# A change to a kernel

A Trainium2 kernel in Tile for eight cores. Each change is traced through the code before it is run; then its result is given, and at the end why.

## The inputs

From the reference program:

~~~python
D_MODEL = 1024
BATCH = 1
SEQ = 1024
DEPTH = 1
HEAD_DIM = 64
ATTN_HEADS = D_MODEL // 2 // HEAD_DIM
RWKV_HEADS = D_MODEL // 2 // HEAD_DIM
ATTN_WIDTH = ATTN_HEADS * HEAD_DIM
RWKV_WIDTH = RWKV_HEADS * HEAD_DIM
ATTN_BRANCHES = ((128, 1), (512, 4), (2048, 16))
DECAY_LORA = 64
AAA_LORA = 64
GATE_LORA = 128
RWKV_PROJ = 3 * RWKV_WIDTH + DECAY_LORA + AAA_LORA + GATE_LORA
IN_PROJ = 3 * ATTN_WIDTH + RWKV_PROJ
D_FF = 4 * D_MODEL
NORM_EPS = 1e-6
GN_EPS = HEAD_DIM * 1e-5
NEG_INF = -1e30
kernel_name = 'hybrid_dilated_attn_rwkv7_encoder'
_first_inputs = setup_float32
~~~

The reference program's inputs, by name, type and shape, before any split over the cores:

~~~text
x: bfloat16 [1, 1024, 1024]
ln1_g: bfloat16 [1, 1024]
w_in: bfloat16 [1, 1024, 3328]
q_norm_g: bfloat16 [1, 64]
k_norm_g: bfloat16 [1, 64]
tshift_prev: bfloat16 [1, 1792]
tshift_next: bfloat16 [1, 1792]
rwkv_w0: bfloat16 [1, 2, 512]
rwkv_w2: bfloat16 [1, 2, 64, 512]
rwkv_a0: bfloat16 [1, 2, 512]
rwkv_a2: bfloat16 [1, 2, 64, 512]
rwkv_g2: bfloat16 [1, 128, 512]
rwkv_k_k: bfloat16 [1, 512]
rwkv_k_a: bfloat16 [1, 512]
rwkv_r_k: bfloat16 [1, 8, 64]
rwkv_gn_w: bfloat16 [1, 512]
rwkv_gn_b: bfloat16 [1, 512]
w_out: bfloat16 [1, 1024, 1024]
ln2_g: bfloat16 [1, 1024]
w_up: bfloat16 [1, 1024, 4096]
w_down: bfloat16 [1, 4096, 1024]
~~~

## The kernel

This version passes the check below. Parts that the changes do not touch are left out, as marked.

~~~python
import numpy as np
import ml_dtypes
import concourse.bass as bass
import concourse.tile as tile
from concourse import mybir
from concourse.kernels.custom_comms.mesh import tile_mesh_allgather_device, tile_mesh_alltoall_device
DT = mybir.dt
BF, F32 = DT.bfloat16, DT.float32
AF = mybir.ActivationFunctionType
ALU = mybir.AluOpType
AX = mybir.AxisListType
GROUPS = [list(range(8))]
ALL = ("core_a", "core_b", "hbm")
DECAY = float(np.exp(-0.5))
W = 144
NEG = -1e30
def input_shard_spec():
    return {
        "rwkv_w0": (None, None, ALL),
        "rwkv_w2": (None, None, None, ALL),
        "rwkv_a0": (None, None, ALL),
        "rwkv_a2": (None, None, None, ALL),
# ... lines 23 to 29 left out
def _bf(a):
    return np.ascontiguousarray(np.asarray(a, np.float32)).astype(ml_dtypes.bfloat16)
def _tables():
    i64 = np.arange(64)
# ... lines 34 to 42 left out
    same = (s // 64) == (u // 64)
# ... lines 44 to 63 left out
    L = np.where(Cn > 0, np.log(np.maximum(Cn, 1)), NEG)
    edge = np.ones((8, 2))
    edge[0, 0] = edge[7, 1] = 0
    slopes = 2.0 ** -np.arange(1, 9, dtype=np.float32)
    return _bf(cb), _bf(edge), _bf(L[None] - slopes[:, None, None] * D[None])
def kernel(tc, ins, outs):
    from contextlib import ExitStack
    nc = tc.nc
    V, S, G, PE = nc.vector, nc.scalar, nc.gpsimd, nc.tensor
# ... lines 73 to 77 left out
    NOSYNC = mybir.DependencyInfo(mybir.DependencyClass.NoSync, mybir.DependencyReason.DATA)
    SYNC = mybir.DependencyInfo(mybir.DependencyClass.Sync, mybir.DependencyReason.DATA)
    def after(m, q, kind=NOSYNC):
        tc.add_manual_dep(m.ins, q.ins.name, kind, reason="order")
        return m
    last_pe = [None]
    def phases(*groups):
        prev = []
        for g in groups:
            dr = None
            if prev:
                dr = PE.drain()
                for q in prev:
                    after(dr, q)
            cur = []
            for th in g:
                m = th()
                last_pe[0] = m
                if dr is not None:
                    after(m, dr)
                cur.append(m)
            prev = cur
    H = (slice(0, 64), slice(64, 128))
    al = slice(0, 128)
    with ExitStack() as st:
# ... lines 103 to 108 left out
        pk = st.enter_context(tc.psum_pool(name="pk", bufs=4))
        def bk(name, shape=(128, 512), dt=F32):
            return pk.tile(list(shape), dt, name=name, tag="bk")
        def pa(tag, name, shape, dt=F32):
            return pk.tile(list(shape), dt, name=name, tag=tag, bufs=1)
        cb = cp.tile([128, cb_np.shape[1]], BF, name="cb")
        nc.scalar.dma_start(out=cb[:, 0:128], in_=cb_d[:, 0:128])
        xv = ins["x"][0].rearrange("(j p) d -> p j d", p=128)
        xt = [ep.tile([128, 1024], BF, name=f"x{j}") for j in range(8)]
        nc.scalar.dma_start(out=xt[0][:], in_=xv[:, 0, :])
        g1 = cp.tile([128, 16], BF, name="g1")
        nc.scalar.dma_start(out=g1[:, 0:8], in_=ins["ln1_g"][0].rearrange("(k p) -> p k", p=128))
        cols = cp.tile([128, 16], BF, name="cols")
        V.memset(cols[:], 0.0)
        tsv = (ins["tshift_prev"][0], ins["tshift_next"][0])
        colL = cp.tile([128, 4], BF, name="colL")
        for i in range(2):
            nc.scalar.dma_start(out=colL[:, 2 * i:2 * i + 2], in_=tsv[i][1536:1792].rearrange("(a p) -> p a", p=128))
        wi = wp.tile([128, 8, 640], BF, name="wi", tag="wi")
# ... lines 128 to 130 left out
        x_sb = cp.tile([128, 1024], BF, name="x_sb")
        nc.sync.dma_start(out=x_sb[:], in_=ins["x"][0][bass.ds(pid * 128, 128)])
        xe = ep.tile([2, 1024], BF, name="xe")
        em = ep.tile([2, 1], BF, name="em")
# ... lines 135 to 137 left out
        def hcol(dst, base):
            return nc.sync.dma_start(out=wi[:, :, dst:dst + 64], in_=wv[:, :, bass.ds(pid * 64 + base, 64)])
        for j in (1, 2, 3):
            nc.sync.dma_start(out=xt[j][:], in_=xv[:, j, :])
# ... lines 142 to 148 left out
        w2a = cp.tile([64, 2, 64], BF, name="w2a")
        w0r = cp.tile([1, 128], BF, name="w0r")
        a2t = cp.tile([128, 2, 64], BF, name="a2t")
# ... lines 152 to 158 left out
        bias = ma.tile([128, 2240], BF, name="bias")
# ... lines 160 to 166 left out
        eps = cp.tile([128, 4], F32, name="eps")
# ... lines 168 to 170 left out
        colf = cp.tile([128, 16], F32, name="colf")
        c0 = cp.tile([128, 4], F32, name="c0")
        diag = cp.tile([128, 4, 3, 128], BF, name="diag")
        last_sig = [None]
        def act_l(m):
            if last_sig[0] is not None:
                after(m, last_sig[0])
            return m
        def rsqrt(out, in_, tmp, scale, e):
            n = out.shape[0]
            act_l(S.activation(tmp, in_, AF.Ln, bias=eps[0:n, e:e + 1], scale=scale))
            return act_l(S.activation(out, tmp, AF.Exp, scale=-0.5))
        def shift_cols(a, b, V):
            for i in range(2):
# ... lines 185 to 195 left out
        E = mybir.EngineType
        man = ExitStack()
        man.enter_context(tc.manual_schedule(engines={E.PE, E.Activation, E.DVE, E.Pool}))
        NE = "natural_log_exp_and_others"
        g1f = ep.tile([128, 8], F32, name="g1f")
        ss = ep.tile([128, 3, 2], F32, name="ss")
        V.memset(ss[:, 0, :], 1.0)
        hl = ep.tile([128, 2, 2], BF, name="hl")
        mine = ep.tile([128, 258], BF, name="mine")
        lora = ma.tile([128, 8, 258], BF, name="lora", tag="lora")
        junk = ep.tile([128, 1024], BF, name="junk")
        junkE = ep.tile([2, 1024], F32, name="junkE")
        xTo = ep.tile([128, 8, 130], BF, name="xTo")
        xT = wp.tile([128, 8, 1024], BF, name="xT", tag="xT")
        rstdB = ma.tile([128, 1024], F32, name="rstdB")
        tags = ("so", "sx", "pT", "op")
        tp_ = [[bk(f"tp0{i}", (128, 2, 512), BF) for i in range(4)], None]
        def xtr(j):
            if j == 4:
                tp_[1] = [pa(tags[i], f"tp1{i}", (128, 2, 512), BF) for i in range(4)]
            for k in range(8):
                PE.transpose(tp_[j // 4][k // 2][:, k % 2, 128 * (j % 4):128 * (j % 4) + 128], xt[j][:, 128 * k:128 * k + 128], ident)
        def xev(half):
            for k in range(8):
                o = xT[:, k, 512 * half:512 + 512 * half]
                i = tp_[half][k // 2][:, k % 2, :]
                if k % 3 == 2:
                    S.activation(o, i, AF.Copy, scale=g1f[:, k:k + 1])
                else:
                    V.tensor_scalar(out=o, in0=i, scalar1=g1f[:, k:k + 1], scalar2=None, op0=ALU.mult)
        V.tensor_copy(g1f[:], g1[:, 0:8])
        S.activation(junk[:], x_sb[:], AF.Square, accum_out=ss[:, 0, 0:1])
        tpo = pa("so", "tpo", (128, 8, 128), BF)
        tpe = pa("sx", "tpe", (128, 8, 2), BF)
        xtr(0)
        for k in range(8):
# ... lines 232 to 244 left out
        shift_cols(0, 2, V)
        lps = pa("pT", "lps", (128, 2, 130))
        rbo = pa("op", "rbo", (128, 130))
        for a in range(2):
            for k in range(8):
# ... lines 250 to 256 left out
        rbS = ep.tile([128, 130], F32, name="rbS")
        S.copy(rbS[:], rbo[:])
        uL = ep.tile([128, 2, 130], BF, name="uL")
        V.tensor_tensor(out=uL[:], in0=lps[:], in1=rbS[:].unsqueeze(1).to_broadcast([128, 2, 130]), op=ALU.mult)
        xtr(1)
        lsh = pa("sx", "lsh", (128, 2, 128))
        for a in range(2):
            for i, o in ((0, 1), (1, 0), (2, 2)):
# ... lines 265 to 271 left out
        after(nc.sync.dma_start(out=cb[:, 128:], in_=cb_d[:, 128:]), msg, SYNC)
        after(hcol(512, 0), msg, SYNC)
        after(hcol(576, 512), msg, SYNC)
        after(nc.sync.dma_start(out=bias[:], in_=b_d[bass.ds(pid, 1)].rearrange("a p f -> (a p) f")), msg, SYNC)
# ... lines 276 to 278 left out
        g2t = cp.tile([128, 64], BF, name="g2t")
        G.dma_start(out=g2t[:], in_=ins["rwkv_g2"][0])
        gnb = cp.tile([128, 2, 64], BF, name="gnb")
# ... lines 282 to 290 left out
        def proj(c, name, hh, tag=None):
            ps = pa(tag, f"{name}{hh}", (128, 512)) if tag else bk(f"{name}{hh}")
            for k in range(8):
                PE.matmul(ps[:], wi[:, k, c:c + 128], xT[:, k, 512 * hh:512 + 512 * hh], start=(k == 0), stop=(k == 7))
            return ps
        U = {}
        def evac_u(g, ps, hh):
            V.tensor_tensor(out=U[g][:, 1 + 512 * hh:513 + 512 * hh], in0=ps[:], in1=rstdB[:, 512 * hh:512 + 512 * hh], op=ALU.mult)
        def proj_u(g, c, hh, tag=None):
            if hh == 0:
                U[g] = ma.tile([128, 1026], BF, name=f"U{g}")
                V.memset(U[g][:, 0:1], 0.0)
                V.memset(U[g][:, 1025:1026], 0.0)
            return proj(c, f"pj{g}", hh, tag)
        pj20 = proj_u(2, 256, 0)
        rb = [bk("rb0", (128, 4, 128)), bk("rb1", (128, 4, 128))]
# ... lines 307 to 315 left out
        oneka = cp.tile([128, 1], F32, name="oneka")
        V.tensor_scalar(out=oneka[:], in0=colf[:, 10:11], scalar1=-1.0, scalar2=1.0, op0=ALU.mult, op1=ALU.add)
        def shift(g, rows, name, M=128):
            ts = [bk(f"{name}{hh}") for hh in range(2)]
            for hh in range(2):
                for i, o in ((0, 1), (1, 0), (2, 2)):
                    PE.matmul(ts[hh][0:M, :], diag[rows, g, i, 0:M], U[g][rows, o + 512 * hh:o + 512 * hh + 512], start=(i == 0), stop=(i == 2))
            return ts
        hv = lambda t, q: t[:, 512 * q:512 * q + 512]
        zp = [pa("so", "zp0", (128, 512)), pa("sx", "zp1", (128, 512))]
        for q in range(2):
            z0 = PE.matmul(zp[q][:], ones[0:1, :], w0r[:].unsqueeze(1).to_broadcast([1, 4, 128]), start=True, stop=False, skip_group_check=True)
        sig = ma.tile([128, 8, 128], BF, name="sig", tag="sig")
        af = ma.tile([128, 1024], BF, name="af", tag="af")
        for q in range(2):
            for b in range(4):
                zm = PE.matmul(zp[q][:, 128 * b:128 * b + 128], lora[0:64, 4 * q + b, 0:128], w2a[:].rearrange("p d c -> p (d c)"), start=False, stop=(b == 3), skip_group_check=True)
            S.activation(sig[:, 4 * q:4 * q + 4, :].rearrange("p b c -> p (b c)"), zp[q][:], AF.Sigmoid)
        ap_ = [pa("pT", "ap0", (128, 512)), pa("op", "ap1", (128, 512))]
        for q in range(2):
            PE.matmul(ap_[q][:], a2t[64:128].rearrange("p d c -> p (d c)"), lora[64:128, 4 * q:4 * q + 4, 0:128], start=True, stop=True)
# ... lines 337 to 340 left out
        S.preload_act_table_set("natural_log_exp_and_others")
        li = [pa("so", "li0", (128, 512)), pa("sx", "li1", (128, 512))]
        le = [pa("pT", "le0", (128, 512)), pa("op", "le1", (128, 512))]
        for lp, w in ((li, 0), (le, 1)):
            for q in range(2):
# ... lines 346 to 349 left out
        kr = ma.tile([128, 1024], BF, name="kr", tag="kr")
        sq = ma.tile([64, 1024], BF, name="sq", tag="sq")
        ff = ma.tile([128, 1024], BF, name="ff", tag="ff")
        kt = ma.tile([128, 1024], BF, name="kt")
# ... lines 354 to 357 left out
        eL = ma.tile([128, 1024], BF, name="eL", tag="eL")
        eN = ma.tile([128, 1024], BF, name="eN", tag="eN")
        eP = ma.tile([128, 1024], BF, name="eP", tag="eP")
        eh = ma.tile([128, 16], F32, name="eh")
# ... lines 362 to 376 left out
        rnt = ma.tile([128, 8], F32, name="rnt")
        rnc = ma.tile([128, 8], BF, name="rnc")
        rsqrt(rnc[:], sk[:], rnt[:], 1.0, 1)
        pj31 = proj_u(3, 384, 1, "sx")
        rk_ = [bk("rk0", (128, 4, 128)), bk("rk1", (128, 4, 128))]
        for b in range(8):
# ... lines 383 to 386 left out
        AR = ma.tile([128, 16, 2, 64], BF, name="AR")
        kk = ma.tile([128, 1024], BF, name="kk", tag="bA")
        bb = ma.tile([128, 1024], BF, name="bb", tag="bB")
        be = ma.tile([128, 16, 64], BF, name="be")
        ka = ma.tile([128, 16, 64], BF, name="ka")
        rkt = ma.tile([128, 1024], BF, name="rkt")
# ... lines 393 to 403 left out
        def prod(name, lhs, rhs, n=64, c0_=0, add=None):
            h = 512 // n
            ts = [bk(f"{name}_{i}", [128, h, n]) for i in range(2)]
            def mm(i, d, c):
                cc = c0_ + i * h + c
                r = []
                ext = add is not None and i == 1
                r.append(lambda: PE.matmul(ts[i][H[d], c, :], lhs(d, cc), rhs(d, cc), start=True, stop=not ext))
                if ext:
                    r.append(lambda: PE.matmul(ts[i][H[d], c, :], ident[H[d], H[d]], add(d, cc), start=False, stop=True))
                return r
            A = [f for c in range(h) for i, d in ((0, 0), (1, 1)) for f in mm(i, d, c)]
            B = [f for c in range(h) for i, d in ((0, 1), (1, 0)) for f in mm(i, d, c)]
            return ts, A, B
        def tprod(name, src):
            ts = [bk(f"{name}_{i}", [128, 8, 64], BF) for i in range(2)]
            def mm(i, d, c):
                return lambda: PE.transpose(ts[i][H[d], c, :], src(d, 8 * i + c), ident[H[d], H[d]])
            return ts, [mm(i, d, c) for c in range(8) for i, d in ((0, 0), (1, 1))], [mm(i, d, c) for c in range(8) for i, d in ((0, 1), (1, 0))]
        def go(*ps):
            phases([f for p in ps for f in p[1]], [f for p in ps for f in p[2]])
            return [p[0] for p in ps]
        def vcopy(dst, ts, h=8):
            V.tensor_copy(dst[:, 0:h, :], ts[0][:])
            S.copy(dst[:, h:2 * h, :], ts[1][:])
        V2 = ma.tile([128, 16, 64], BF, name="V2")
        Ab = mp.tile([128, 16, 128], BF, name="Ab")
        Ak = ma.tile([128, 16, 128], BF, name="Ak", tag="lora")
        RR = mp.tile([128, 16, 2, 64], BF, name="RR")
        bt = ma.tile([128, 16, 64], BF, name="bt", tag="af")
        kT_ = ma.tile([128, 16, 64], BF, name="kT_", tag="eP")
        Bm = ma.tile([128, 16, 64], BF, name="Bm", tag="sig")
        TT = ma.tile([128, 16, 64], BF, name="TT0", tag="eN")
        qraw = ma.tile([128, 1024], F32, name="qraw")
        rS = mp.tile([128, 1024], BF, name="rS")
        gt = mp.tile([128, 8, 64], BF, name="gt")
        e2 = ma.tile([128, 16], F32, name="e2")
        cat = cp.tile([128, 1024], BF, name="cat")
# ... lines 442 to 449 left out
        def qkevac(q, ps):
            V.tensor_tensor(out=hv(qraw, q), in0=ps[:], in1=rstdB[:, 512 * q:512 + 512 * q], op=ALU.mult)
        wo = wp.tile([128, 8, 1024], BF, name="wo")
        wuA = [wp.tile([128, 8, 512], BF, name=f"wu{q}") for q in range(5)]
        wuv = ins["w_up"][0].rearrange("(k p) n -> p k n", p=128)
        after(nc.sync.dma_start(out=wo[0:64], in_=ins["w_out"][0, 0:512].rearrange("(r p) n -> p r n", p=64)), zm, SYNC)
        after(nc.sync.dma_start(out=wo[64:128], in_=ins["w_out"][0, 512:1024].rearrange("(r p) n -> p r n", p=64)), zm, SYNC)
# ... lines 457 to 459 left out
        qsq = tp.tile([128, 1024], BF, name="qsq")
        qrn = tp.tile([128, 1024], F32, name="qrn")
        qT = tp.tile([64, 4, 256], BF, name="qT")
        kT = tp.tile([64, 4, 256], BF, name="kT")
        vown = tp.tile([128, 8, 64], BF, name="vown")
        voth = tp.tile([72, 8, 2, 64], BF, name="voth")
        qkg = cp.tile([64, 3], F32, name="qkg")
# ... lines 467 to 471 left out
        S.activation(hv(qsq, 1), hv(qraw, 1), AF.Square)
        V.tensor_tensor(out=Ab[:, 0:8, 0:64], in0=abt[0][:], in1=mAh(0), op=ALU.mult)
        V.tensor_tensor(out=Bm[:, 0:8, :], in0=bmt[0][:], in1=mB, op=ALU.mult)
        V.tensor_tensor(out=Ab[:, 8:16, 0:64], in0=abt[1][:], in1=mAh(0), op=ALU.mult)
        V.tensor_tensor(out=Bm[:, 8:16, :], in0=bmt[1][:], in1=mB, op=ALU.mult)
        r_ps = [pa("pT", "r_ps0", (128, 512)), pa("sx", "r_ps1", (128, 512))]
        wb = [r_ps[1]]
        def warm(n):
            for _ in range(n):
                PE.matmul(wb[-1][:, 256:512], ident, cb[:, 320:576], start=True, stop=True)
        warm(6)
        sqk = [pa("so", "sqk0", (128, 512)), pa("op", "sqk1", (128, 512))]
        for q in range(2):
            for i, o in ((0, 1), (1, 0), (2, 2)):
                PE.matmul(r_ps[q][:], diag[H[0], 2, i, :], U[2][H[0], o + 512 * q:o + 512 * q + 512], start=(i == 0), stop=(i == 2))
            S.copy(hv(rS, q), r_ps[q][:])
            G.tensor_tensor(out=AR[:, cq(q), 1, :], in0=c8(hv(rS, q)), in1=c8(hv(eL, q)), op=ALU.mult)
            PE.matmul(sqk[q][:], onesbd, hv(qsq, q), start=True, stop=True)
        for q in range(2):
            G.tensor_tensor(out=hv(rkt, q), in0=hv(rS, q), in1=hv(kt, q), op=ALU.mult)
            rsqrt(hv(qrn, q), sqk[q][:], hv(qrn, q), 1.0 / 64, 0)
        V.tensor_copy(qkg[:, 0:2], cols[0:64, 12:14])
        V.tensor_scalar(out=qkg[:, 2:3], in0=qkg[:, 0:1], scalar1=qkg[:, 1:2], scalar2=0.125, op0=ALU.mult, op1=ALU.mult)
        def qkT(hh):
            pv = lambda a, b: a.rearrange("p (s r) -> p s r", r=4)[b, 128 * hh:128 * hh + 128, :]
            o = lambda t: t[:, :, 128 * hh:128 * hh + 128].rearrange("p r s -> p s r")
            V.tensor_tensor(out=o(kT), in0=pv(qraw, H[1]), in1=pv(qrn, H[1]), op=ALU.mult)
            V.scalar_tensor_tensor(out=o(qT), in0=pv(qraw, H[0]), scalar=qkg[:, 2:3], in1=pv(qrn, H[0]), op0=ALU.mult, op1=ALU.mult)
        t5 = wp.tile([128, 8, 640], BF, name="wu5", tag="wi")
        nc.sync.dma_start(out=t5[:, :, 0:512], in_=wuv[:, :, 2560:3072])
        t67 = wp.tile([128, 8, 1024], BF, name="wu67", tag="xT")
        nc.sync.dma_start(out=t67[:], in_=wuv[:, :, 3072:4096])
        wu.extend([lambda k, q: t5[:, k, 128 * q:128 * q + 128], lambda k, q: t67[:, k, 128 * q:128 * q + 128], lambda k, q: t67[:, k, 512 + 128 * q:640 + 128 * q]])
        def ev_tr(ts, dst):
            V.tensor_copy(dst[:, 0:8, :], ts[0][:])
            S.copy(dst[:, 8:16, :], ts[1][:])
        def p_ak(q):
            return prod(f"ak{q}", lambda d, c: ka[H[d], c, :], ARr, n=128, c0_=8 * q)
        def ev_ak(q, ts):
            for i in range(2):
                o = Ak[:, 8 * q + 4 * i:8 * q + 4 * i + 4, :]
                S.copy(o, ts[i][:])
                G.tensor_tensor(out=o, in0=o, in1=mA, op=ALU.mult)
        vcS = mp.tile([128, 8, 64], BF, name="vcS")
        def v_mm():
            vc = pa("op", "vc", (128, 8, 64))
            for b in range(8):
                for i, o in ((0, 1), (1, 0), (2, 2)):
                    PE.matmul(vc[:, b, :], U[3][0:64, o + 128 * b:o + 128 * b + 128], diag[0:64, 3, i, 0:64], start=(i == 0), stop=(i == 2))
            return vc
        def v_ev(vc):
            S.copy(vcS[:], vc[:])
            for d in range(2):
                for u in range(2):
                    G.tensor_copy(V2[H[d], u:16:2, :], vcS[H[u], :, :])
        gw = {}
        def gate0():
            bon_ps = pa("op", "bon", (128, 8))
            for b in range(8):
                PE.matmul(bon_ps[:, b:b + 1], rkt[:, 128 * b:128 * b + 128], cols[:, 11:12], start=True, stop=True)
            gw["bon"] = mp.tile([128, 8], F32, name="bon")
            V.tensor_copy(gw["bon"][:], bon_ps[:])
        def gate2():
            pre = mp.tile([128, 8, 64], F32, name="pre")
            G.tensor_tensor(out=pre[:], in0=vcS[:], in1=gw["bon"][:].unsqueeze(2).to_broadcast([128, 8, 64]), op=ALU.mult)
            gw[0] = gwg = mp.tile([128, 8, 64], BF, name="gwg")
            G.tensor_tensor(out=gwg[:], in0=gt[:], in1=gnb[:, 0:1, :].to_broadcast([128, 8, 64]), op=ALU.mult)
            gw[1] = preb = mp.tile([128, 8, 64], BF, name="preb")
            G.tensor_tensor(out=preb[:], in0=pre[:], in1=gnb[:, 1:2, :].to_broadcast([128, 8, 64]), op=ALU.add)
            G.tensor_tensor(out=preb[:], in0=preb[:], in1=gt[:], op=ALU.mult)
        b_own = bias[:, 0:512].rearrange("p (h f) -> p h f", h=2)
        b_oth = bias[:, 512:2240].rearrange("p (h d f) -> p h d f", h=2, d=6)
        lsum = tp.tile([128, 8], F32, name="lsum")
        on = tp.tile([128, 8, 64], BF, name="on")
        W_, banks = {}, {}
        others = lambda r: [q for q in range(4) if q != r]
        def scores(i):
            banks[i] = sx = pa("sx", f"sx{i}", [128, 512])
            if i == 8:
                return
            r, h = divmod(i, 2)
            lo_ = 0 if h == 0 else 112
            so = pa("so", f"so{i}", [128, 512])
            wb.append(so)
            qq = qT[:, r, 128 * h:128 * h + 128]
            PE.matmul(so[:, 0:256], qq, kT[:, r, :], start=True, stop=True)
            for u, q in enumerate(others(r)):
                PE.matmul(sx[:, W * u:W * u + W], qq, kT[:, q, lo_:lo_ + W], start=True, stop=True)
            W_["s", i] = so, sx
        def softmax(i):
            r, h = divmod(i, 2)
            so, sx = W_["s", i]
            sb = t2.tile([128, 688], F32, name=f"sb{i}", tag="sb")
            mx = t2.tile([128, 3], F32, name=f"mx{i}", tag="mx")
            V.tensor_tensor_reduce(out=sb[:, 0:256], in0=so[:, 0:256], in1=b_own[:, h, :], scale=1.0, scalar=-3e38, op0=ALU.add, op1=ALU.max, accum_out=mx[:, 0:1])
            W_["sb", i] = sb, mx
        def softmax2(i):
            r, h = divmod(i, 2)
            so, sx = W_["s", i]
            sb, mx = W_["sb", i]
            V.tensor_tensor_reduce(out=sb[:, 256:688], in0=sx[:, 0:432], in1=b_oth[:, h, 3 - r:6 - r, :].rearrange("p d f -> p (d f)"), scale=1.0, scalar=-3e38, op0=ALU.add, op1=ALU.max, accum_out=mx[:, 1:2])
            V.tensor_scalar(out=mx[:, 2:3], in0=mx[:, 0:1], scalar1=mx[:, 1:2], scalar2=-1.0, op0=ALU.max, op1=ALU.mult)
        def sexp(i):
            sb, mx = W_["sb", i]
            pe_ = t2.tile([128, 688], BF, name=f"pe{i}", tag="pe")
            act_l(S.activation(pe_[:], sb[:], AF.Exp, bias=mx[:, 2:3], accum_out=lsum[:, i:i + 1]))
            W_["pe", i] = pe_
        def ptr(i, u):
            pe_ = W_["pe", i]
            if u == 0:
                W_["pT", i] = pa("pT", f"pT{i}", [128, 8, 128], BF)
                for b in range(2):
                    PE.transpose(W_["pT", i][:, b, :], pe_[:, 128 * b:128 * b + 128], ident)
            for b in ((0, 1), (2, 3, 4, 5))[u]:
                PE.transpose(W_["pT", i][0:72, 2 + b, :], pe_[:, 256 + 72 * b:256 + 72 * b + 72], ident)
        def ptev(i):
            pT = W_["pT", i]
            pts = t2.tile([128, 8, 128], BF, name=f"pts{i}", tag="pts")
            S.copy(pts[:, 0:2, :], pT[:, 0:2, :])
            V.tensor_copy(pts[0:72, 2:8, :], pT[0:72, 2:8, :])
            W_["pts", i] = pts
        def pv_(i):
            r, h = divmod(i, 2)
            pts = W_["pts", i]
            op_ = banks[i + 1][:, 432:496]
            for b in range(2):
                PE.matmul(op_, pts[:, b, :], vown[:, 2 * r + b, :], start=(b == 0), stop=False)
            for b in range(6):
                PE.matmul(op_, pts[0:72, 2 + b, :], voth[:, 2 * others(r)[b // 2] + h, b % 2, :], start=False, stop=(b == 5))
        def onev(i):
            op_ = banks[i + 1][:, 432:496]
            rl = t2.tile([128, 1], F32, name=f"rl{i}", tag="rl")
            V.reciprocal(rl[:], lsum[:, i:i + 1])
            S.activation(on[:, i, :], op_, AF.Copy, scale=rl[:])
        def o_tr(h):
            oT_ = W_["oT", h] = pa("pT", f"oT{h}", [128, 4, 128], BF)
            for r in range(4):
                PE.transpose(oT_[0:64, r, :], on[:, 2 * r + h, :], ident)
        def o_ev(h):
            V.tensor_copy(cat[0:64, 512 * h:512 * h + 512].rearrange("c (p r) -> c r p", r=4), W_["oT", h][0:64, :, :])
        V.memset(e2[:], 0.0)
        def tt(lev):
            oT, Pk = TT, Pn
            return prod(f"tt{lev}", Pk, lambda d, c: oT[H[d], c, :])
        def ttev(lev, ts):
            t = ma.tile([128, 16, 64], BF, name=f"TT{lev + 1}", tag=("eL", "eN")[lev % 2])
            for u in range(2):
                V.tensor_tensor(out=t[:, 8 * u:8 * u + 8, :], in0=ts[u][:], in1=TT[:, 8 * u:8 * u + 8, :], op=ALU.add)
            return t
        def newP(lev):
            return ma.tile([128, 16, 64], BF, name=f"P{lev}", tag=("bA", "bB")[lev % 2])
        def evPT(lev, ts):
            t = mp.tile([128, 16, 64], BF, name=f"PT{lev}", tag="PT", bufs=2)
            S.copy(t[:, 0:8, :], ts[0][:])
            V.tensor_copy(t[:, 8:16, :], ts[1][:])
            return lambda d, c: t[H[d], c, :]
        of = lambda t: lambda d, c: t[H[d], c, :]
        tsP, tsT = go(prod("p0", Pt, Pn), prod("pt0", Pn, Pt))
        P = newP(0)
        vcopy(P[:], tsP)
        V.tensor_tensor(out=TT[:], in0=i2.unsqueeze(1).to_broadcast([128, 16, 64]), in1=Ab[:, :, 0:64], op=ALU.subtract)
        Pt = evPT(0, tsT)
        Pn = of(P)
        gps_ = pa("sx", "g_ps", (128, 8, 64))
        for b in range(8):
            PE.matmul(gps_[:, b, :], lora[:, b, 128:256], g2t[:], start=True, stop=True)
        S.copy(gt[:], gps_[:])
        vo_ps = pa("pT", "vo", [128, 8, 64], BF)
        vx_ps = pa("so", "vx", [72, 16, 64], BF)
        uv = U[3][64:128, 1:1025].rearrange("p (s r) -> p s r", r=4)
        for r in range(4):
            for h in range(2):
                i = 2 * r + h
                PE.transpose(vo_ps[:, i, :], uv[:, 128 * h:128 * h + 128, r], ident[64:128, 64:128])
                for b in range(2):
                    s0_ = (0 if h == 0 else 112) + 72 * b
                    PE.transpose(vx_ps[:, 2 * i + b, :], uv[:, s0_:s0_ + 72, r], ident[64:128, 64:128])
        S.copy(vown[:], vo_ps[:])
        qkT(0)
        p_bt = lambda: tprod("trbt", be_)
        p_kt = lambda: tprod("trkt", lambda d, c: ka[H[d], c, :])
        second = [lambda: [prod("pt1", Pn, Pt), tprod("trat", at_)], lambda: [prod("pt2", Pn, Pt), p_ak(0)],
                  lambda: [prod("pt3", Pn, Pt), p_ak(1)], lambda: [p_bt(), p_kt()]]
        for lev in range(5):
            i = lev - 1
            nxt = prod(f"p{lev + 1}", Pt, Pn) if lev < 4 else prod("akv", lambda d, c: Ak[H[d], c, 0:64], lambda d, c: V2[H[d], c, :])
            tsTT, tsP = go(tt(lev), nxt)
            if lev > 1:
                ptr(i - 1, 0)
                ptr(i - 1, 1)
            TT = ttev(lev, tsTT)
            if lev == 4:
                S.copy(RR[:, 0:8, 1, :], tsP[0][:])
                S.copy(RR[:, 8:16, 1, :], tsP[1][:])
                ptev(i - 1)
                scores(i)
                pv_(i - 1)
                softmax(i)
                softmax2(i)
                onev(i - 1)
                sexp(i)
                (tsr,) = go(prod("ar", be_, lambda d, c: AR[H[d], c, 1, :]))
                V.tensor_tensor(out=Ab[:, 0:8, 64:128], in0=tsr[0][:], in1=mAh(1), op=ALU.mult)
                S.copy(Ab[:, 8:16, 64:128], tsr[1][:])
                G.tensor_tensor(out=Ab[:, 8:16, 64:128], in0=Ab[:, 8:16, 64:128], in1=mAh(1), op=ALU.mult)
                break
            P = newP(lev + 1)
            S.copy(P[:, 0:8, :], tsP[0][:])
            S.copy(P[:, 8:16, :], tsP[1][:])
            tsA, tsB = go(*second[lev]())
            if lev > 1:
                ptev(i - 1)
            if i >= 0:
                scores(i)
            if lev == 0:
                vc = v_mm()
            if lev > 1:
                pv_(i - 1)
            if lev < 3:
                Pt = evPT(lev + 1, tsA)
            Pn = of(P)
            if lev == 0:
                ev_tr(tsB, RR[:, :, 0, :])
                v_ev(vc)
                V.tensor_copy(voth[:].rearrange("p a c b -> p (a c) b"), vx_ps[:])
                qkT(1)
            elif lev < 3:
                ev_ak(lev - 1, tsB)
            else:
                ev_tr(tsA, bt[:])
                ev_tr(tsB, kT_[:])
            if i >= 0:
                softmax(i)
                softmax2(i)
            if lev > 1:
                onev(i - 1)
            if i >= 0:
                sexp(i)
                warm(1)
        V.tensor_tensor(out=e2[0:64, 0:15], in0=eh[0:64, 0:15], in1=eh[0:64, 1:16], op=ALU.mult)
        V.tensor_tensor(out=e2[64:128, 1:16], in0=eh[64:128, 1:16], in1=eh[64:128, 0:15], op=ALU.mult)
        Xn = mp.tile([128, 16, 128], BF, name="Xn")
        tsx = go(*[prod(f"x{q}", lambda d, c: TT[H[d], c, :], lambda d, c: RR[H[d], c].rearrange("p a t -> p (a t)"), n=128, c0_=8 * q) for q in range(2)])
        ptr(3, 0)
        ptr(3, 1)
        for q in range(2):
            V.tensor_scalar_mul(Xn[:, 8 * q:8 * q + 4, :], tsx[q][0][:], -1.0)
            S.activation(Xn[:, 8 * q + 4:8 * q + 8, :], tsx[q][1][:], AF.Copy, scale=-1.0)
        ptev(3)
        scores(4)
        MT = ma.tile([128, 16, 64], BF, name="MT", tag="sq")
        (ts,) = go(prod("mt", lambda d, c: Xn[H[d], c, 0:64], lambda d, c: bt[H[d], c, :]))
        for u in range(2):
            V.tensor_tensor(out=MT[:, 8 * u:8 * u + 8, :], in0=ts[u][:], in1=i2.unsqueeze(1).to_broadcast([128, 8, 64]), op=ALU.add)
        gps = [bk(f"gps{i}", [128, 8, 64]) for i in range(2)]
        opened = {}
        def into(key, *a, **kw):
            m = PE.matmul(*a, start=key not in opened, skip_group_check=True, **kw)
            if key in opened:
                after(m, opened[key])
            else:
                opened[key] = m
            return m
        def gmm(i, d, c):
            o = gps[i][H[d], c, :]
            cc = 8 * i + c
            if cc == (15 if d == 0 else 0):
                return []
            stop = cc == (0 if d == 0 else 15)
            return [lambda: into(("g", i, d), o, kT_[H[d], cc, :], V2[H[d], cc, :], stop=False),
                    lambda: into(("g", i, d), o, bt[H[d], cc, :], Xn[H[d], cc, 64:128], stop=stop)]
        phases([f for c in range(8) for i, d in ((0, 0), (1, 1)) for f in gmm(i, d, c)],
               [f for c in range(8) for i, d in ((0, 1), (1, 0)) for f in gmm(i, d, c)])
        pv_(3)
        softmax(4)
        softmax2(4)
        onev(3)
        sexp(4)
        Hs = ma.tile([128, 16, 64], BF, name="Hs", tag="ff")
        V.memset(Hs[0:64, 0, :], 0.0)
        V.memset(Hs[64:128, 15, :], 0.0)
        QT = ma.tile([128, 16, 64], BF, name="QT", tag="kr")
        def ymm(u):
            for c in (2 * u, 2 * u + 1):
                o = W_["yp"][64 * (c % 2):64 * (c % 2) + 64, c // 2, :]
                into(("y", c % 2), o, Ak[:, c, 64:128], V2[:, c, :], stop=False)
                into(("y", c % 2), o, Ab[:, c, 64:128], Xn[:, c, 64:128], stop=False)
        from functools import partial as F
        T0, T1, TE = (lambda i: F(ptr, i, 0)), (lambda i: F(ptr, i, 1)), (lambda i: F(ptev, i))
        SC, SA, SB, PV, ON, Y = [(lambda fn: lambda i: F(fn, i))(fn) for fn in (scores, softmax, softmax2, pv_, onev, ymm)]
        def q_mm(u):
            if u == 0:
                W_["q"] = prod("qt", lambda d, c: Xn[H[d], c, 0:64], lambda d, c: Ab[H[d], c, 64:128])
                phases(W_["q"][1])
            else:
                phases([], W_["q"][2])
        def q_ev(u):
            V.tensor_tensor(out=QT[:, 8 * u:8 * u + 8, :], in0=W_["q"][0][u][:], in1=AR[:, 8 * u:8 * u + 8, 1, :], op=ALU.add)
            if u:
                W_["yp"] = bk("yp", [128, 8, 64])
        SE, WM = (lambda i: F(sexp, i)), F(warm, 1)
        steps = [[T0(4), T1(4)], [TE(4), SC(5), F(gate0)], [SA(5), F(q_mm, 0), WM], [PV(4), SB(5), ON(4), SE(5)], [F(q_mm, 1), WM, F(gate2)],
                 [T0(5), F(q_ev, 0)], [T1(5), F(q_ev, 1), Y(0)], [TE(5), SC(6), Y(1)], [SA(6), PV(5)], [SB(6), ON(5), SE(6), Y(2), Y(3)],
                 [T0(6), Y(4)], [T1(6), TE(6), SC(7)], [SA(7), PV(6)], [SB(7), ON(6), SE(7), F(o_tr, 0), Y(5)], [T0(7), F(o_ev, 0), Y(6), Y(7)]]
        for s in range(0, 15):
            for d in range(2):
                c = s if d == 0 else 15 - s
                n = c + 1 if d == 0 else c - 1
                g = gps[c // 8][H[d], c % 8, :]
                if s:
                    PE.matmul(g, MT[H[d], c, :], Hs[H[d], c, :], start=False, stop=True, skip_group_check=True)
                if d == 0:
                    V.tensor_scalar_mul(Hs[H[d], n, :], g, e2[H[d], c:c + 1])
                else:
                    S.activation(Hs[H[d], n, :], g, AF.Copy, scale=e2[H[d], c:c + 1])
            for f in steps[s]:
                f()
        ptr(7, 1)
        ptev(7)
        scores(8)
        yp = W_["yp"]
        for s in range(16):
            c = (7 - s // 2) if s % 2 == 0 else (8 + s // 2)
            o = yp[64 * (c % 2):64 * (c % 2) + 64, c // 2, :]
            PE.matmul(o, QT[:, c, :], Hs[:, c, :], start=False, stop=True, skip_group_check=True)
        pv_(7)
        st8 = mp.tile([128, 6, 8], F32, name="st8")
        ysq = mp.tile([128, 8, 64], F32, name="ysq", tag="fB")
        yc = mp.tile([128, 8, 64], BF, name="yc")
        yg = mp.tile([128, 8, 64], BF, name="yg")
        yb = mp.tile([128, 8, 64], BF, name="yb")
        S.activation(ysq[:], yp[:], AF.Square)
        V.reduce_sum(st8[:, 0, :], yp[:], axis=AX.X)
        V.reduce_sum(st8[:, 3, :], ysq[:], axis=AX.X)
        V.tensor_scalar_mul(st8[:, 1, :], st8[:, 0, :], 1.0 / 64)
        V.tensor_tensor(out=st8[:, 2, :], in0=st8[:, 0, :], in1=st8[:, 1, :], op=ALU.mult)
        V.tensor_tensor(out=st8[:, 3, :], in0=st8[:, 3, :], in1=st8[:, 2, :], op=ALU.subtract)
        V.tensor_scalar_max(st8[:, 3, :], st8[:, 3, :], 0.0)
        rsqrt(st8[:, 5, :], st8[:, 3, :], st8[:, 4, :], 1.0 / 64, 2)
        onev(7)
        o_tr(1)
        wb.append(pa("op", "idle", (128, 512)))
        warm(24)
        V.tensor_tensor(out=yc[:], in0=yp[:], in1=st8[:, 1, :].unsqueeze(2).to_broadcast([128, 8, 64]), op=ALU.subtract)
        V.tensor_tensor(out=yg[:], in0=yc[:], in1=gw[0][:], op=ALU.mult)
        o_ev(1)
        yT = [pa(("so", "sx")[u], f"yT{u}", [128, 512], BF) for u in range(2)]
        for u in range(2):
            hs = slice(4 * u, 4 * u + 4)
            V.tensor_tensor(out=yg[:, hs, :], in0=yg[:, hs, :], in1=st8[:, 5, hs].unsqueeze(2).to_broadcast([128, 4, 64]), op=ALU.mult)
            V.tensor_tensor(out=yb[:, hs, :], in0=yg[:, hs, :], in1=gw[1][:, hs, :], op=ALU.add)
            for b in range(4):
                PE.transpose(yT[u][64:128, 128 * b:128 * b + 128], yb[:, 4 * u + b, :], ident)
            (S.copy, V.tensor_copy)[u](cat[64:128, 512 * u:512 * u + 512], yT[u][64:128, :])
        warm(18)
        man.close()
        catr = cp.tile([128, 8, 128], BF, name="catr")
        tile_mesh_alltoall_device(tc, catr[:], cat[:].rearrange("p (s f) -> p s f", s=8), replica_groups=GROUPS)
        mst.close()
        with tc.sbuf_pool(name="mlp", bufs=1) as lp_:
            wd = [lp_.tile([128, 4, 1024], BF, name=f"wd{q}") for q in range(8)]
            wdv = ins["w_down"][0].rearrange("(k p) n -> p k n", p=128)
            x2p = [pa(t, f"x2p{t}", (128, 512)) for t in ("so", "sx")]
            g2f = lp_.tile([128, 8], BF, name="g2f")
            V.tensor_copy(g2f[:], g1[:, 8:16])
            for hh in range(2):
                for r in range(8):
                    om = PE.matmul(x2p[hh][:], catr[:, r, :], wo[:, r, 512 * hh:512 * hh + 512], start=(r == 0), stop=(r == 7))
                    if hh == 0 and r == 0:
                        om0 = om
            for q in range(8):
                after(nc.sync.dma_start(out=wd[q][:], in_=wdv[:, 4 * q:4 * q + 4, :]), om0, SYNC)
            x2b = lp_.tile([128, 1024], BF, name="x2b")
            x2 = lp_.tile([128, 1024], F32, name="x2")
            h2 = lp_.tile([128, 8, 128], BF, name="h2")
            for hh in range(2):
                cs = slice(512 * hh, 512 * hh + 512)
                V.tensor_tensor(out=x2b[:, cs], in0=x2p[hh][:], in1=x_sb[:, cs], op=ALU.add)
                hp = bk(f"h2p{hh}", [128, 4, 128], BF)
                for k in range(4):
                    PE.transpose(hp[:, k, :], x2b[:, 512 * hh + 128 * k:512 * hh + 128 * k + 128], ident)
                V.tensor_tensor(out=h2[:, 4 * hh:4 * hh + 4, :], in0=hp[:], in1=g2f[:, 4 * hh:4 * hh + 4].unsqueeze(2).to_broadcast([128, 4, 128]), op=ALU.mult)
            for hh in range(2):
                cs = slice(512 * hh, 512 * hh + 512)
                V.tensor_tensor(out=x2[:, cs], in0=x2p[hh][:], in1=x_sb[:, cs], op=ALU.add)
            ss2 = lp_.tile([128, 4], F32, name="ss2")
            junk2 = lp_.tile([128, 1024], BF, name="junk2")
            S.activation(junk2[:], x2[:], AF.Square, accum_out=ss2[:, 0:1])
            V.tensor_scalar(out=ss2[:, 1:2], in0=ss2[:, 0:1], scalar1=1.0 / 1024, scalar2=1e-6, op0=ALU.mult, op1=ALU.add)
            V.reciprocal(ss2[:, 2:3], ss2[:, 1:2])
            act = lp_.tile([128, 32, 128], BF, name="act")
            for f in range(8):
                up = bk(f"up{f}")
                for q in range(4):
                    for k in range(8):
                        PE.matmul(up[:, 128 * q:128 * q + 128], wu[f](k, q), h2[:, k, :], start=(k == 0), stop=(k == 7))
                rel = lp_.tile([128, 512], F32, name=f"rel{f}", tag="rel", bufs=2)
                S.activation(rel[:], up[:], AF.Relu)
                V.tensor_tensor(out=act[:, 4 * f:4 * f + 4, :].rearrange("p a b -> p (a b)"), in0=rel[:], in1=up[:], op=ALU.mult)
            o0 = 0
            for n, nw in enumerate((256, 256, 256, 256)):
                dn = bk(f"dn{n}", [128, nw])
                for f in range(32):
                    PE.matmul(dn[:], act[:, f, :], wd[f // 4][:, f % 4, o0:o0 + nw], start=(f == 0), stop=(f == 31))
                fin = lp_.tile([128, nw], BF, name=f"fin{n}")
                V.scalar_tensor_tensor(out=fin[:], in0=dn[:], scalar=ss2[:, 2:3], in1=x2[:, o0:o0 + nw], op0=ALU.mult, op1=ALU.add)
                full = lp_.tile([128, 8, nw], BF, name=f"full{n}")
                tile_mesh_allgather_device(tc, full[:], fin[:], "R p f -> S p R f", replica_groups=GROUPS)
                nc.sync.dma_start(out=outs[0][0].rearrange("(r p) n -> p r n", p=128)[:, :, o0:o0 + nw], in_=full[:])
                o0 += nw
~~~

## The check

Each version is built for the chip and then run in the instruction-level simulator with its race detector on. The run must end, and the outputs must be finite and agree with the reference within bounds. A version can fail by a data race, a semaphore race, a deadlock, NaN or inf, wrong values, a read of memory that it has not written, or a refusal by the build. The simulator fills memory that was never written with NaN and refuses most reads of bytes that still belong to an earlier tile. Tile gives a tile its slot at its first write; tiles of one tag take their slots in the order in which the code first writes them, while other ready work may be reordered; a deadlock over slots is found when the kernel is built. The race detector takes semaphore waits and drains, with what follows from them, as order. Queue order serves between TensorE's matmuls and transposes, except in the row-tile case below; on another engine it does not order a compute instruction's write after an earlier compute instruction's read, whatever the distance. It also counts as data races, when nothing orders them, two engines on one PSUM bank and 32-partition quadrant, reads included; two matmuls from different row tiles of one tiling mode into one bank and quadrant; and two Pool instructions in which different Q7 cores both read or both write the same 16 partitions, the cores being counted from each operand's start partition. A wait on an engine's compute instruction covers its earlier compute instructions. Most reads of SBUF or PSUM bytes last written under another tensor's name are refused, padding included.

## Change 1, to the kernel above

~~~diff
--- before.py
+++ after.py
@@ -546,9 +546,7 @@
         W_, banks = {}, {}
         others = lambda r: [q for q in range(4) if q != r]
         def scores(i):
-            banks[i] = sx = pa("sx", f"sx{i}", [128, 512])
-            if i == 8:
-                return
+            sx = pa("sx", f"sx{i}", [128, 432])
             r, h = divmod(i, 2)
             lo_ = 0 if h == 0 else 112
             so = pa("so", f"so{i}", [128, 512])
@@ -593,13 +591,14 @@
         def pv_(i):
             r, h = divmod(i, 2)
             pts = W_["pts", i]
-            op_ = banks[i + 1][:, 432:496]
+            banks[i] = pa("op", f"o{i}", [128, 64])
+            op_ = banks[i][:]
             for b in range(2):
                 PE.matmul(op_, pts[:, b, :], vown[:, 2 * r + b, :], start=(b == 0), stop=False)
             for b in range(6):
                 PE.matmul(op_, pts[0:72, 2 + b, :], voth[:, 2 * others(r)[b // 2] + h, b % 2, :], start=False, stop=(b == 5))
         def onev(i):
-            op_ = banks[i + 1][:, 432:496]
+            op_ = banks[i][:]
             rl = t2.tile([128, 1], F32, name=f"rl{i}", tag="rl")
             V.reciprocal(rl[:], lsum[:, i:i + 1])
             S.activation(on[:, i, :], op_, AF.Copy, scale=rl[:])
@@ -665,15 +664,20 @@
                 S.copy(RR[:, 8:16, 1, :], tsP[1][:])
                 ptev(i - 1)
                 scores(i)
+                warm(3)
                 pv_(i - 1)
                 softmax(i)
                 softmax2(i)
-                onev(i - 1)
-                sexp(i)
                 (tsr,) = go(prod("ar", be_, lambda d, c: AR[H[d], c, 1, :]))
                 V.tensor_tensor(out=Ab[:, 0:8, 64:128], in0=tsr[0][:], in1=mAh(1), op=ALU.mult)
                 S.copy(Ab[:, 8:16, 64:128], tsr[1][:])
                 G.tensor_tensor(out=Ab[:, 8:16, 64:128], in0=Ab[:, 8:16, 64:128], in1=mAh(1), op=ALU.mult)
+                onev(i - 1)
+                sexp(i)
+                scores(4)
+                warm(2)
+                softmax(4)
+                softmax2(4)
                 break
             P = newP(lev + 1)
             S.copy(P[:, 0:8, :], tsP[0][:])
@@ -717,12 +721,15 @@
         for q in range(2):
             V.tensor_scalar_mul(Xn[:, 8 * q:8 * q + 4, :], tsx[q][0][:], -1.0)
             S.activation(Xn[:, 8 * q + 4:8 * q + 8, :], tsx[q][1][:], AF.Copy, scale=-1.0)
+        sexp(4)
         ptev(3)
-        scores(4)
+        warm(2)
         MT = ma.tile([128, 16, 64], BF, name="MT", tag="sq")
         (ts,) = go(prod("mt", lambda d, c: Xn[H[d], c, 0:64], lambda d, c: bt[H[d], c, :]))
         for u in range(2):
             V.tensor_tensor(out=MT[:, 8 * u:8 * u + 8, :], in0=ts[u][:], in1=i2.unsqueeze(1).to_broadcast([128, 8, 64]), op=ALU.add)
+        pv_(3)
+        onev(3)
         gps = [bk(f"gps{i}", [128, 8, 64]) for i in range(2)]
         opened = {}
         def into(key, *a, **kw):
@@ -742,11 +749,6 @@
                     lambda: into(("g", i, d), o, bt[H[d], cc, :], Xn[H[d], cc, 64:128], stop=stop)]
         phases([f for c in range(8) for i, d in ((0, 0), (1, 1)) for f in gmm(i, d, c)],
                [f for c in range(8) for i, d in ((0, 1), (1, 0)) for f in gmm(i, d, c)])
-        pv_(3)
-        softmax(4)
-        softmax2(4)
-        onev(3)
-        sexp(4)
         Hs = ma.tile([128, 16, 64], BF, name="Hs", tag="ff")
         V.memset(Hs[0:64, 0, :], 0.0)
         V.memset(Hs[64:128, 15, :], 0.0)
@@ -770,9 +772,9 @@
             if u:
                 W_["yp"] = bk("yp", [128, 8, 64])
         SE, WM = (lambda i: F(sexp, i)), F(warm, 1)
-        steps = [[T0(4), T1(4)], [TE(4), SC(5), F(gate0)], [SA(5), F(q_mm, 0), WM], [PV(4), SB(5), ON(4), SE(5)], [F(q_mm, 1), WM, F(gate2)],
-                 [T0(5), F(q_ev, 0)], [T1(5), F(q_ev, 1), Y(0)], [TE(5), SC(6), Y(1)], [SA(6), PV(5)], [SB(6), ON(5), SE(6), Y(2), Y(3)],
-                 [T0(6), Y(4)], [T1(6), TE(6), SC(7)], [SA(7), PV(6)], [SB(7), ON(6), SE(7), F(o_tr, 0), Y(5)], [T0(7), F(o_ev, 0), Y(6), Y(7)]]
+        steps = [[F(gate0), T0(4), T1(4)], [TE(4), SC(5)], [SA(5), PV(4)], [SB(5), ON(4), SE(5), F(q_mm, 0)], [F(q_mm, 1), WM, F(gate2)],
+                 [T0(5), F(q_ev, 0)], [T1(5), TE(5), SC(6)], [SA(6), PV(5), F(q_ev, 1)], [SB(6), ON(5), SE(6), Y(0)], [Y(1), Y(2)],
+                 [T0(6), Y(3)], [T1(6), TE(6), SC(7)], [SA(7), PV(6), Y(4)], [SB(7), ON(6), SE(7), Y(5)], [Y(6), Y(7), F(o_tr, 0)]]
         for s in range(0, 15):
             for d in range(2):
                 c = s if d == 0 else 15 - s
@@ -786,9 +788,10 @@
                     S.activation(Hs[H[d], n, :], g, AF.Copy, scale=e2[H[d], c:c + 1])
             for f in steps[s]:
                 f()
+        o_ev(0)
+        ptr(7, 0)
         ptr(7, 1)
         ptev(7)
-        scores(8)
         yp = W_["yp"]
         for s in range(16):
             c = (7 - s // 2) if s % 2 == 0 else (8 + s // 2)
@@ -801,6 +804,7 @@
         yg = mp.tile([128, 8, 64], BF, name="yg")
         yb = mp.tile([128, 8, 64], BF, name="yb")
         S.activation(ysq[:], yp[:], AF.Square)
+        onev(7)
         V.reduce_sum(st8[:, 0, :], yp[:], axis=AX.X)
         V.reduce_sum(st8[:, 3, :], ysq[:], axis=AX.X)
         V.tensor_scalar_mul(st8[:, 1, :], st8[:, 0, :], 1.0 / 64)
@@ -808,10 +812,9 @@
         V.tensor_tensor(out=st8[:, 3, :], in0=st8[:, 3, :], in1=st8[:, 2, :], op=ALU.subtract)
         V.tensor_scalar_max(st8[:, 3, :], st8[:, 3, :], 0.0)
         rsqrt(st8[:, 5, :], st8[:, 3, :], st8[:, 4, :], 1.0 / 64, 2)
-        onev(7)
         o_tr(1)
         wb.append(pa("op", "idle", (128, 512)))
-        warm(24)
+        warm(16)
         V.tensor_tensor(out=yc[:], in0=yp[:], in1=st8[:, 1, :].unsqueeze(2).to_broadcast([128, 8, 64]), op=ALU.subtract)
         V.tensor_tensor(out=yg[:], in0=yc[:], in1=gw[0][:], op=ALU.mult)
         o_ev(1)
~~~

### Trace

1. The hunks, in order.
- `scores`: `sx` becomes a local tile [128, 432] on tag "sx"; the `i == 8` case goes.
- `pv_`/`onev`: the output moves from columns 432:496 of the next `sx` bank to its own tile `o{i}` [128, 64] on tag "op".
- Level 4: `warm(3)` after `scores(3)`; `onev(2)` and `sexp(3)` move behind the "ar" product; `scores(4)`, `warm(2)`, `softmax(4)`, `softmax2(4)` come in.
- After `Xn`: `sexp(4)`, `ptev(3)`, `warm(2)`; `scores(4)` goes.
- After `MT`: `pv_(3)`, `onev(3)`; the old block after the `gps` phases goes.
- `steps` is rearranged: 15 lists.
- Tail: `o_ev(0)` and `ptr(7, 0)` come after the loop, `scores(8)` goes, `onev(7)` comes earlier, `warm(24)` becomes `warm(16)`.

2. Shape and initialisation of `sx`. Three matmuls write `sx[:, W * u:W * u + W]` with W = 144: columns 0:144, 144:288, 288:432. `softmax2` reads `sx[:, 0:432]`. 432 fp32 values are 1728 bytes, inside one 2 KiB bank. Every byte read is written under that name.

3. Accumulation in `o{i}`. Eight matmuls go to the 64 columns: two with `start=(b == 0)`, then six with stop at `b == 5`. The first clears the bits of the bank over all four quadrants, as the Trainium skill's PSUM page states for `first_mm`; the other seven add. No other group is open in that bank, so the sum is right. The stationary operands have 128 and 72 rows from partition 0, which is one row tile. `onev` reads `banks[i][:]`, set by `pv_(i)` for the same i.

4. Does the single "op" slot close a cycle? The order of first writes, from the code:
- `sqk1`, read by `rsqrt`; `vc` at level 0, read by `S.copy(vcS[:], vc[:])` in `v_ev` at level 0.
- `o0` at level 2 with `onev(0)` at the end of level 2; `o1` at level 3 with `onev(1)`; `o2` at level 4 with `onev(2)` after "ar"; `o3` after MT with `onev(3)` on the next line.
- `bon` in step 0, read by `V.tensor_copy(gw["bon"][:], bon_ps[:])`.
- `o4` step 2, `onev(4)` step 3; `o5` step 7, `onev(5)` step 8; `o6` step 12, `onev(6)` step 13; `o7` by `pv_(7)`, then `onev(7)`.
- `idle`, written by `warm(16)`.

Each last reader stands before the next first write in code, so no wait points forward.

5. The "so" and "sx" slots. `g_ps` is copied to `gt` before the levels. `vx` is read at level 0 by the `voth` copy, and `scores(0)` is at level 1. At level 4, `softmax(3)` and `softmax2(3)` precede `scores(4)`. `so4` is last written by `warm(2)` after `ptev(3)`; `so5` comes in step 1. `so5` is last written by the WM of step 4; `so6` comes in step 6. `sx5` is read in step 3, `sx6` (step 6) in step 8, `sx7` (step 11) in step 13. After `sx7` comes `yT1`, and `so7` is read in step 12 before `yT0`. This closes.

6. Do the new warm matmuls spoil scores? `warm` writes `wb[-1][:, 256:512]` with start=True. At level 4 `wb[-1]` is `so3` for `warm(3)` and `so4` for the first `warm(2)`; scores are in columns 0:256. Start clears bits, not data, and those score groups are finished, so the values survive. The scores use 64 rows and `warm` uses 128, hence different tiling modes, outside the check's row-tile rule; both are TensorE in queue order. `softmax` stands after the warm and reads the same tile, so Tile's bank tracking makes VectorE wait for both. The later `warm(2)` stands after `softmax(4)`, and the same tracking orders that write after the read. No bank conflict.

7. The "pT" slot. `pT2` is evacuated by `ptev(2)` at level 4; `pT3` by `ptev(3)`; `pT4` is written in step 0 and evacuated in step 1; `pT5` in steps 5 and 6, evacuated in step 6; `pT6` in steps 10 and 11, evacuated in step 11. `oT0` is written in step 14 and read by `o_ev(0)` after the loop. Then `ptr(7, 0)`, `ptr(7, 1)`, `ptev(7)`, then `oT1`. Had `T0(7)` stayed in step 14 ahead of `o_ev(0)`, the single slot would be in question; it was moved behind it. Closed by `o_ev(0)` before `ptr(7, 0)`.

`o_tr(0)` needs `on` for i = 0, 2, 4, 6; the last is `onev(6)` in step 13. `ptr(7, 0)` needs `pe7` from step 13.

8. The `t2` tiles. `sb4` and `mx4` are first written after `sexp(3)` read `sb3`, `mx3`. `sexp(4)` stands after both `ptr(3, ...)`, so `pe3` is already read. `pts3` is read by `pv_(3)` before `ptev(4)`. `pe6` (step 8) follows `ptr(5, 1)` (step 6). Even one buffer per tag would fit this order; the count is in an omitted line and is not needed.

9. The "bk" slots, four. Level 4: `tt4` and `akv` fill four. `ttev` and the two `RR` copies precede "ar", so its slots come free without `onev(2)` or `sexp(3)`. "ar" is evacuated to `Ab`, then the four `x` tiles, `mt`, `gps` (two) as before. `qt` takes two in steps 3 and 4; `q_ev(0)` is in step 5 and `q_ev(1)` in step 7. `yp` is created by `q_ev(1)` and first written by `Y(0)` in step 8. Order holds.

10. Are the arguments of `steps` complete and defined in time? `q_mm(0)` index 3, `q_mm(1)` index 4, `q_ev(0)` 5, `q_ev(1)` 7. Y: 0 at 8; 1, 2 at 9; 3 at 10; 4 at 12; 5 at 13; 6, 7 at 14. All eight occur once. `into(("y", c % 2), ...)` starts for c = 0 on partitions 0:64 and c = 1 on 64:128, different quadrants, so neither clears the other. `gate0` (0) precedes `gate2` (4). There are 15 lists for `range(0, 15)`.

11. Row tiles around `q_mm`. `phases([], ...)` puts no drain between the two halves of `qt`. Half A writes tile 0 on partitions 0:64 from rows 0:64 and tile 1 on 64:128 from rows 64:128; half B writes the complementary partitions. In one bank each quadrant gets only one row tile. The recurrence keeps the same property: `gps[c // 8][H[d], ...]` always comes from rows H[d].

12. Tail. `onev(7)` stands after `pv_(7)` and before `o_tr(1)`, which reads `on` for i = 7. VectorE runs the reciprocal before the reductions and needs only `lsum` from step 13. ScalarE and VectorE both read `yp`; Tile serialises two engines on one bank of a tensor. `idle` is never read, so fewer warm matmuls alter no value.

13. Dataflow of `scores(4)` at level 4: `qT` and `kT` come from `qkT(0)` and `qkT(1)`, the latter at level 0. r = 2, h = 0 gives bias slice 1:4, legal in six. `lsum[:, 4:5]` is written by `sexp(4)` before `onev(4)`.

14. Weighing. No fault was found. The riskiest new access is the `o{i}` tile in the single "op" slot, shared with `bon`; it closes because `onev(3)` stands before `gate0` and the `bon` copy before `pv_(4)`. Next is the `warm` write beside unread scores, closed by disjoint columns and bank tracking. Omitted lines (pool setup among them) leave a small remainder. A pass is forecast.

Verdict before the run: it passes the check (chance of passing: 90 in 100).

### Result

The version passed the check.

## Why change 1 passed

A near version deadlocked:

~~~text
concourse.bass_interp.DeadlockException: Deadlock detected!
Tile bon_1953 (needed by I-1954, InstMatmult from kernel.py::531) is waiting for a slot of tag 'op' of pool 'pk' (bufs=1); all of that tag's slots are held by o4_1944.
If the tiles on a line above must be live at the same time, raise bufs= for their tag or give some of them another tag.
Core 0, ins I-1955, InstMatmult from kernel.py::531 deadlocked waiting for instruction I-1954, InstMatmult from kernel.py::531 to start in instruction I-1955
Core 0, ins I-1956, InstMatmult from kernel.py::531 deadlocked waiting for instruction I-1955, InstMatmult from kernel.py::531 to start in instruction I-1956
[cut]
~~~

From that version to this one:

~~~diff
--- before.py
+++ after.py
@@ -773,5 +773,5 @@
                 W_["yp"] = bk("yp", [128, 8, 64])
         SE, WM = (lambda i: F(sexp, i)), F(warm, 1)
-        steps = [[T0(4), T1(4)], [TE(4), SC(5)], [SA(5), PV(4), F(gate0)], [SB(5), ON(4), SE(5), F(q_mm, 0)], [F(q_mm, 1), WM, F(gate2)],
+        steps = [[F(gate0), T0(4), T1(4)], [TE(4), SC(5)], [SA(5), PV(4)], [SB(5), ON(4), SE(5), F(q_mm, 0)], [F(q_mm, 1), WM, F(gate2)],
                  [T0(5), F(q_ev, 0)], [T1(5), TE(5), SC(6)], [SA(6), PV(5), F(q_ev, 1)], [SB(6), ON(5), SE(6), Y(0)], [Y(1), Y(2)],
                  [T0(6), Y(3)], [T1(6), TE(6), SC(7)], [SA(7), PV(6), Y(4)], [SB(7), ON(6), SE(7), Y(5)], [Y(6), Y(7), F(o_tr, 0)]]
~~~

The attention outputs move onto tag "op", which has one slot (`bufs=1` in `pa`) and also carries `bon`. Its easiest break is a tile first written before the last reader of its predecessor stands in the code.

Here `F(gate0)` opens step 0. `onev(3)` has already read `o3`. The `V.tensor_copy(gw["bon"][:], bon_ps[:])` inside `gate0` then frees the slot before `PV(4)` in step 2 writes `o4`, and `ON(4)` in step 3 frees it before `PV(5)` in step 7.

The near version had `[SA(5), PV(4), F(gate0)]` in step 2 and `ON(4)` only in step 3. `o4` took the slot, so the `bon` matmul asked for it while `o4`'s last reader was still ahead in the code. The message says this outright: `bon_1953` waits for tag 'op', "held by o4_1944". The likely rest of the cycle is on VectorE: under `manual_schedule` the `bon` copy stands before the `V.reciprocal` that `onev(4)` needs, so the slot can never be released.

The deciding rule comes from the check's statement and the message: first writes of one tag follow code order, so with one slot the previous tile's last reader must come first in the code where, as here under `manual_schedule`, it or what it needs would otherwise stand behind the new tile's accesses. That build gave no program.

The trace in hindsight. The forecast was right. Step 4 decided it: it listed the first writes on "op" with each last reader, and placed `bon` between `onev(3)` and `o4`. Step 14 named that same pair as the riskiest access, which is exactly where the near version broke.

The recounts agree: 1728 bytes, 15 lists, eight `Y` calls, bias slice 1:4, and the step numbers of the `so`, `sx` and `pT` tiles.

Step 8 met an omitted buffer count for `t2` but argued from an order that fits one buffer. The pass settles, for the simulator, the doubts on the "bk" slots, the `warm` writes beside unread scores, and the missing drain between the two `q_mm` halves. Chip behaviour is not run.

To carry over. When results move onto a tag with one slot that other tiles use, list the tiles in code order of first write and check that each one's last reader stands before the next first write, including small helper tiles such as `bon`.
